# A change to a kernel

A Trainium2 kernel in Tile. Each change is traced through the code before it is run; then its result is given, and at the end why.

## The inputs

From the reference program:

~~~python
D_MODEL = 1024
BATCH = 1
SEQ = 256
DEPTH = 2
D_MIX = D_MODEL
CONV_WIDTH = D_MIX // 4
CONV_GROUPS = 4
CONV_K = 31
MLA_HEADS = 8
MLA_NOPE = 64
MLA_ROPE = 32
MLA_QK = MLA_NOPE + MLA_ROPE
MLA_V = 64
MLA_WIDTH = MLA_HEADS * MLA_V
Q_LORA = 768
KV_LORA = 256
ROPE_THETA = 10000.0
Q_BLOCK = 128
SG_WIDTH = D_MIX - CONV_WIDTH - MLA_WIDTH
SG_HEADS = 4
SG_HEAD_DIM = SG_WIDTH // SG_HEADS
SG_CHUNK = 128
IN_SIZES = (CONV_WIDTH, CONV_WIDTH, CONV_WIDTH,
            Q_LORA, KV_LORA, MLA_ROPE, MLA_WIDTH,
            SG_WIDTH, SG_WIDTH, SG_WIDTH)
IN_COLS = 3 * CONV_WIDTH + Q_LORA + KV_LORA + MLA_ROPE + MLA_WIDTH + 3 * SG_WIDTH
EPS = 1e-6
N_MIXERS = 2
N_A_LAYERS = (DEPTH + N_MIXERS - 1) // N_MIXERS
N_B_LAYERS = DEPTH // N_MIXERS
HG_HEADS = 8
HG_DK = D_MODEL // HG_HEADS
HG_DV = D_MODEL // HG_HEADS
HG_CHUNK = 128
LRU_WIDTH = D_MODEL
LRU_BLOCKS = 4
LRU_BW = LRU_WIDTH // LRU_BLOCKS
CONV_W = 4
CONV_LEFT = 2
LRU_C = 8.0
PEER_HEADS = 8
PEER_NKEYS = 128
def setup_inputs(seed=0):
    out = dict(first_inputs(seed))
    for name, value in second_inputs(seed + 1).items():
        if name != "x":
            out[name + "_2"] = value
    return out
def setup_inputs(seed=0):
    import zlib
    import numpy as np
    out = dict(_drawn_inputs(seed))
    spreads = {}
    factors = {'conv_b': 4.064,
     'conv_ln_g': 3.832,
     'conv_ln_b': 7.373,
     'conv_pw_b': 5.03,
     'q_norm_g': 3.666,
     'qk_q_g': 3.71,
     'qk_k_g': 4.058,
     'sg_ln_g': 8.0,
     'sg_ln_b': 8.0,
     'norm_g_2': 5.044,
     'hg_norm_g_2': 8.0,
     'lru_conv_b_2': 2.864,
     'lru_b_a_2': 41.224,
     'lru_b_x_2': 32.484,
     'final_g_2': 8.646}
    for name, (base, spread) in spreads.items():
        noise = np.random.default_rng([zlib.crc32(name.encode()), seed]).standard_normal(out[name].shape)
        drawn = base * np.exp(spread * noise) if base else spread * noise
        out[name] = __import__('jax').numpy.asarray(drawn.astype(out[name].dtype))
    for name, factor in factors.items():
        out[name] = (out[name] * factor).astype(out[name].dtype)
    return out
~~~

## The kernel

This version passes the check below. Parts that the changes do not touch are left out, as marked.

~~~python
import numpy as np
import concourse.bass as bass
import concourse.bacc as _bacc
import concourse.tile as tile
from concourse import mybir
from concourse.bass_utils import run_bass_kernel_spmd as _run
F32 = mybir.dt.float32
U32 = mybir.dt.uint32
F32R = mybir.dt.float32r
U8 = mybir.dt.uint8
BF16 = mybir.dt.bfloat16
AF = mybir.ActivationFunctionType
ALU = mybir.AluOpType
AX = mybir.AxisListType
P = 128
S = 256
D = 1024
# ... lines 18 to 20 left out
HG_LEVELS = (128, 64, 32, 16, 8, 4, 2, 1)
# ... lines 22 to 27 left out
def _offsets(spec, base=0, layers=1):
    off, at = {}, base
# ... lines 30 to 47 left out
def _pack(i):
# ... lines 49 to 54 left out
        for c0, n in W1_GROUPS:
# ... lines 56 to 77 left out
    a["hgout"] = _groups(i["hg_w_out_2"][0], ((0, 512), (512, 512)))
    a["lruin"] = _groups(i["lru_w_in_2"][0], [(512 * n, 512) for n in range(4)])
    a["lruout"] = _groups(i["lru_w_out_2"][0], ((0, 512), (512, 512)))
# ... lines 81 to 103 left out
    half = 16
# ... lines 105 to 112 left out
class Kernel:
# ... lines 114 to 120 left out
        self.ps = pool("ps", 4, space=bass.MemoryType.PSUM)
        self.acc = pool("acc", 4, space=bass.MemoryType.PSUM)
    def t(self, pool, shape, name, dt=F32, **k):
        return pool.tile(list(shape), dt, name=name, **k)
    def psum(self, shape=(P, 512), name="ps"):
        n = int(np.prod(shape[1:]))
        x = self.ps.tile([P, 512], F32, name="ps")
        x = x[:shape[0], :n]
        if len(shape) == 2:
            return x
        if len(shape) == 3:
            return x.rearrange("p (a b) -> p a b", a=shape[1])
        return x.rearrange("p (a b c) -> p a b c", a=shape[1], b=shape[2])
    def w(self, name, off, n, k=8):
        per = min(k, SLOT // n)
        out = []
        for c in range(0, k, per):
            m = min(per, k - c)
            x = self.wp.tile([P, SLOT], F32, name="w")
            self.nc.sync.dma_start(x[:, :m * n], self.A[name][:, off + c * n:off + (c + m) * n])
            out += [x[:, i * n:(i + 1) * n] for i in range(m)]
        return out
    def pow(self, out, in_, scale, expo):
        nc = self.nc
        nc.gpsimd.tensor_scalar(out, in_, float(scale), EPS, op0=ALU.mult, op1=ALU.add)
# ... lines 146 to 148 left out
        nc.gpsimd.tensor_tensor(out, out, e.to_broadcast(list(out.shape)), op=ALU.pow)
    def rstd(self, out, in_, n):
        self.pow(out, in_, 1.0 / n, self.mhalf)
# ... lines 152 to 170 left out
        self.hT = self.t(k, (P, 8, S), "hT")
# ... lines 172 to 174 left out
    def broadcast_row(self, pool, name, at, n, tile_name):
        x = self.t(pool, (P, n), tile_name)
        r = self.A[name]
        self.nc.scalar.dma_start(x, bass.AP(tensor=r.tensor, offset=r.offset + at, ap=[[0, P], [1, n]]))
        return x
    def ada(self, pool, n):
# ... lines 181 to 183 left out
        cond = self.broadcast_row(pool, "crow", 0, D, "crow")
        nc.scalar.activation(cond, cond, AF.Silu)
        for l, j in self.ada_todo[:n]:
            w = self.t(pool, (P, D), "adaw", bufs=2)
            nc.sync.dma_start(w, self.A[f"ada{l}"][:, j * D:(j + 1) * D])
            junk = self.t(pool, (P, D), "adaj", BF16)
            nc.vector.scalar_tensor_tensor(junk, w, 1.0, cond, op0=ALU.mult, op1=ALU.mult,
                                           accum_out=self.mod[l][:, j:j + 1])
# ... lines 192 to 194 left out
    def ada_done(self, l):
        nc, m = self.nc, self.mod[l]
        b0 = C2["b_ada_2"] + l * 48
        nc.vector.tensor_tensor(m, m, self.cols[:, b0:b0 + 48], op=ALU.add)
        for h in range(2):
            sc = m[:, 24 * h + 8:24 * h + 16]
            g0 = C2["norm_g_2"] + l * 16 + h * 8
            nc.vector.scalar_tensor_tensor(sc, sc, 1.0, self.cols[:, g0:g0 + 8], op0=ALU.add, op1=ALU.mult)
    def gate_rows(self, pool, l, h):
        nc = self.nc
        g = self.t(pool, (P, D), "gate")
        for n in range(2):
            ps = self.psum((P, 4, P))
            for j in range(4):
                c = 24 * h + 16 + 4 * n + j
                nc.tensor.matmul(ps[:, j], self.mod[l][:, c:c + 1].to_broadcast([P, P]), self.ident,
                                 start=True, stop=True)
            nc.scalar.activation(g[:, n * 512:(n + 1) * 512].rearrange("p (j f) -> p j f", j=4), ps, AF.Copy)
        return g
    def col(self, name, j, layer=None):
        at = (C1[(name, layer)] if layer is not None else C2[name]) + j
        return self.cols[:, at:at + 1]
    def row(self, name, n, layer):
        at = R1[(name, layer)] - R1[("conv_pw_b", layer)]
        return self.rows[:, at:at + n]
    def rms_x(self, pool, b):
        nc = self.nc
        rs = self.t(pool, (P, 1), "rs", bufs=2)
        junk = self.t(pool, (P, D), "junk", BF16)
# ... lines 224 to 237 stand in the diff
                elif shift:
                    nc.vector.tensor_scalar(o, ps[:, j], scale(c), shift(c), op0=ALU.mult, op1=ALU.add)
                else:
                    nc.vector.tensor_scalar(o, ps[:, j], scale(c), None, op0=ALU.mult)
    def norm_hT(self, pool, scale, shift=None):
        for b in range(2):
# ... lines 244 to 250 stand in the diff
        k = src.shape[1]
        for j in range(0, nblk, 2):
            m = min(2, nblk - j)
            ps = self.psum((P, 2, S))
            for a in range(m):
                for c in range(k):
                    nc.tensor.matmul(ps[:, a], w[c][:, n0 + (j + a) * P:n0 + (j + a + 1) * P], src[:, c],
                                     start=c == 0, stop=c == k - 1)
            yield j, m, ps
    def proj(self, ps, w, n0, n, b, src=None, start=True, stop=True):
        src = self.hT[:, :, b * P:(b + 1) * P] if src is None else src
        k = src.shape[1]
# ... lines 263 to 275 stand in the diff
        if gain is None:
            nc.vector.tensor_tensor(xs, ps, xs, op=ALU.add)
        else:
            tmp = self.t(self.gp, (P, 512), "addx")
            nc.vector.tensor_tensor(tmp, ps, gain[:, n * 512:(n + 1) * 512], op=ALU.mult)
            nc.vector.tensor_tensor(xs, tmp, xs, op=ALU.add)
    def first_layer(self, l):
        nc, tc = self.nc, self.tc
        with tc.tile_pool(name=f"l{l}", bufs=1) as pl, tc.tile_pool(name=f"m{l}", bufs=2) as pm:
            offs, o = [], 0
            for _, n in W1_GROUPS:
                offs.append(o)
                o += 8 * n
            W = lambda g: self.w(f"win{l}", offs[g], W1_GROUPS[g][1])
            self.norm_hT(pl, lambda c: self.col("norm_g", c, l))
            n_row = R_FINAL // 2
            self.rows = self.broadcast_row(pl, "rows", l * n_row, n_row, "rows")
            y = self.t(pl, (P, 2, D), "y")
            cT = self.t(pl, (P, 8, S), "cT")
            pss = self.acc.tile([P, 4, P], F32, name="acc")
            for g in range(2):
                w = W(g)
                for j, m, ps in self.proj_T(w, 0, 4):
                    sq = self.t(pm, (P, 2, S), "sq")
                    nc.scalar.activation(sq, ps, AF.Square)
                    for a in range(m):
                        f = 4 * g + j + a
                        gain = self.col("q_norm_g", f, l) if f < 6 else self.col("kv_norm_g", f - 6, l)
                        nc.vector.tensor_scalar(cT[:, f], ps[:, a], gain, None, op0=ALU.mult)
                        for b in range(2):
                            nc.tensor.matmul(pss[:, (0 if f < 6 else 2) + b], sq[:, a, b * P:(b + 1) * P],
                                             self.ones[:, :P], start=f == 0 and b == 0, stop=f == 7 and b == 1,
                                             skip_group_check=True)
            wm = self.t(pl, (P, 1024), "wm")
            nc.sync.dma_start(wm, self.A[f"wmid{l}"][:, 6656:7680])
            cr = self.t(pl, (P, 4), "cr")
            nc.vector.tensor_copy(cr, pss[:, :, 0])
            self.rstd(cr[:, 0:2], cr[:, 0:2], 768)
            self.rstd(cr[:, 2:4], cr[:, 2:4], 256)
# ... lines 315 to 317 left out
            pa, pg = [ps for _, _, ps in self.proj_T(w, 0, 4)]
            sg = self.t(pl, (P, 2, S), "sg")
            nc.scalar.activation(sg, pg, AF.Sigmoid)
# ... lines 321 to 324 left out
            for b in range(2):
                ps = self.psum((P, 288))
                self.proj(ps, w, 0, 288, b)
# ... lines 328 to 330 left out
            pu = []
            w = W(3)
            for b in range(2):
                ps = self.psum((P, 512))
                self.proj(ps, w, 0, 512, b)
                pu.append(ps)
            sgu = self.sgu(l, pl, pm, wm, pu)
            sc, rl = self.scores(pl, pm, qT, kT)
            cv = self.conv(l, pl, yp)
            self.ada(pl, 48)
            z = self.t(pl, (P, 2, 768), "z")
            for g, c0, n in ((4, 0, 512), (6, 512, 256)):
                w = W(g)
                for b in range(2):
# ... lines 345 to 370 stand in the diff
        for nm in ("qk_q_g", "qk_k_g"):
            for h in range(2):
                g = self.row(nm, 96, l)[:, 64 + 16 * h:80 + 16 * h][:, None].to_broadcast([P, 2, 16])
                for tn, tab in (("c", self.cos), ("s", self.sin)):
                    x = self.t(pl, (P, 2, 16), f"rt_{nm}_{tn}{h}")
                    nc.vector.tensor_tensor(x, tab, g, op=ALU.mult)
                    tabs[nm, tn, h] = x
        def rope(out, src, nm, b, n):
            bc = lambda x: x[:, b][:, None].to_broadcast([P, n, 16])
            r = [self.t(pm, (P, 8, 16), f"r{i}")[:, :n] for i in range(4)]
            lo, hi = src[:, :, :16], src[:, :, 16:]
            nc.vector.tensor_tensor(r[0], lo, bc(tabs[nm, "c", 0]), op=ALU.mult)
            nc.vector.tensor_tensor(r[1], hi, bc(tabs[nm, "s", 1]), op=ALU.mult)
            nc.vector.tensor_tensor(r[2], lo, bc(tabs[nm, "s", 0]), op=ALU.mult)
            nc.vector.tensor_tensor(r[3], hi, bc(tabs[nm, "c", 1]), op=ALU.mult)
            nc.vector.tensor_tensor(out[:, :, :16], r[0], r[1], op=ALU.subtract)
            nc.vector.tensor_tensor(out[:, :, 16:], r[2], r[3], op=ALU.add)
        krr = self.t(pl, (P, 2, 32), "krr")
        krs = self.t(pl, (P, 2), "krs")
        for b in range(2):
            rope(krr[:, b][:, None], kr[:, b][:, None], "qk_k_g", b, 1)
            j = self.t(pm, (P, 32), "krj")
            nc.scalar.activation(j, kr[:, b], AF.Square, accum_out=krs[:, b:b + 1])
# ... lines 394 to 398 left out
        for b in range(2):
            cs = lambda c: cT[:, c, b * P:(b + 1) * P]
            q = self.t(pm, (P, 8, 96), "q")
            for n in range(2):
                ps = self.psum((P, 384))
# ... lines 404 to 406 left out
                nc.scalar.activation(q[:, 4 * n:4 * n + 4], ps.rearrange("p (a b) -> p a b", a=4), AF.Copy,
                                     scale=cr[:, b:b + 1])
            k = self.t(pm, (P, 8, 96), "k")
            for n in range(2):
                ps = self.psum((P, 512))
# ... lines 412 to 415 left out
                nc.scalar.activation(k[:, 4 * n:4 * n + 4, :64], kv[:, :, :64], AF.Copy, scale=cr[:, 2 + b:3 + b])
                nc.scalar.activation(v[:, b, 4 * n:4 * n + 4], kv[:, :, 64:], AF.Copy, scale=cr[:, 2 + b:3 + b])
            sq = self.t(pm, (P, 8, 96), "sq8", bufs=1)
            ssq = self.t(pm, (P, 2, 8), "ssq")
            nc.vector.tensor_tensor(sq, q, q, op=ALU.mult)
            nc.vector.tensor_reduce(ssq[:, 0], sq, axis=AX.X, op=ALU.add)
            sk = self.t(pm, (P, 8, 64), "sk8", bufs=1)
# ... lines 423 to 428 left out
            bc = lambda i, n: ssq[:, i, :, None].to_broadcast([P, 8, n])
# ... lines 430 to 434 left out
            for src, dst, gn, at in ((q, qT, "gq", b), (k, kT, "gk", 1 - b)):
                for n in range(2):
# ... lines 437 to 439 left out
                    if n:
                        nc.scalar.activation(dst[:, 4 * n:4 * n + 4, at], ps, AF.Copy,
                                             scale=self.col(gn, 0, l)[:96])
# ... lines 443 to 446 left out
    def scores(self, pl, pm, qT, kT):
        nc = self.nc
        scale = 96.0 ** -0.5
        sc = self.t(pl, (P, 8, 3, P), "sc")
        rl = self.t(pl, (P, 8, 2), "rl")
        mask3 = self.mask[:, None].to_broadcast([P, 2, P])
        for h in range(8):
# ... lines 454 to 463 left out
            nc.scalar.activation(sc[:, h, 0], sc[:, h, 0], AF.Exp, scale=scale, bias=nm[:, 0:1],
                                 accum_out=rl[:, h, 0:1])
            nc.scalar.activation(sc[:, h, 1:], sc[:, h, 1:], AF.Exp, scale=scale, bias=nm[:, 1:2],
                                 accum_out=rl[:, h, 1:2])
        nc.vector.reciprocal(rl, rl)
        return sc, rl
    def values(self, pm, sc, rl, v, y):
        nc = self.nc
        po = [[self.acc.tile([P, 4, P], F32, name="acc") for _ in range(2)] for _ in range(2)]
        for h in range(8):
            ps = self.psum((P, 3, P))
            for a in range(3):
                nc.tensor.transpose(ps[:, a], sc[:, h, a], self.ident)
            pT = self.t(pm, (P, 3, P), "pT")
            if h % 2:
                nc.scalar.activation(pT, ps, AF.Copy)
            else:
                nc.vector.tensor_copy(pT, ps)
            vv = [v[:, b, h - h % 2:h - h % 2 + 2].rearrange("p a d -> p (a d)") for b in range(2)]
            o = [po[b][h // 4][:, h % 4] for b in range(2)]
            nc.tensor.matmul(o[0], pT[:, 0], vv[0], start=True, stop=True)
            nc.tensor.matmul(o[1], pT[:, 1], vv[1], start=True, stop=False)
            nc.tensor.matmul(o[1], pT[:, 2], vv[0], start=False, stop=True)
        for b in range(2):
            yv = y[:, b, 256:768].rearrange("p (h d) -> p h d", h=8)
            for g in range(2):
                for e in range(2):
                    hs = slice(4 * g + e, 4 * g + 4, 2)
                    nc.vector.tensor_tensor(yv[:, hs], po[b][g][:, e::2, e * 64:(e + 1) * 64],
                                            rl[:, hs, b:b + 1].to_broadcast([P, 2, 64]), op=ALU.mult)
    def conv(self, l, pl, yp):
        nc = self.nc
        cv = self.t(pl, (P, 2, S), "cv")
        o = [None, None]
        for j in range(31):
            for f in range(2):
                dst = cv[:, f] if j == 30 else self.t(pl, (P, S), f"cvb{f}", bufs=2)
# ... lines 501 to 508 left out
    def conv_out(self, l, pl, cv, wm, y):
        nc = self.nc
        om = self.t(pl, (P, P), "om")
        nc.vector.memset(om, 1.0 / 256)
        ps = self.psum((P, S))
        for f in range(2):
            nc.tensor.matmul(ps, om, cv[:, f], start=f == 0, stop=f == 1)
        sq = self.t(pl, (P, 2, S), "cvs")
        for f in range(2):
            nc.vector.scalar_tensor_tensor(cv[:, f], ps, -1.0, cv[:, f], op0=ALU.mult, op1=ALU.add)
            nc.scalar.activation(sq[:, f], cv[:, f], AF.Square)
        ps = self.psum((P, 2, P))
        for b in range(2):
            for f in range(2):
                nc.tensor.matmul(ps[:, b], sq[:, f, b * P:(b + 1) * P], om, start=f == 0, stop=f == 1)
        rs = self.t(pl, (P, 2), "cvr")
        nc.vector.tensor_copy(rs, ps[:, :, 0])
        self.rstd(rs, rs, 1)
        ps = self.psum((P, 2, P))
        for b in range(2):
            nc.tensor.matmul(ps[:, b], rs[:, b:b + 1].to_broadcast([P, P]), self.ident, start=True, stop=True)
        cz = self.t(pl, (P, 2, S), "cz")
        for f in range(2):
            nc.vector.tensor_tensor(cv[:, f], ps.rearrange("p a b -> p (a b)"), cv[:, f], op=ALU.mult)
            nc.scalar.activation(cz[:, f], cv[:, f], AF.Silu, scale=self.col("conv_ln_g", f, l),
                                 bias=self.col("conv_ln_b", f, l))
        for b in range(2):
            ps = self.psum((P, 256))
            for f in range(2):
                nc.tensor.matmul(ps, cz[:, f, b * P:(b + 1) * P], wm[:, f * 256:(f + 1) * 256],
                                 start=f == 0, stop=f == 1)
            nc.vector.tensor_tensor(y[:, b, :256], ps, self.row("conv_pw_b", 256, l), op=ALU.add)
    def sgu(self, l, pl, pm, wm, pu):
        nc = self.nc
        ws = self.t(pl, (P, 4, P), "ws")
        nc.gpsimd.affine_select(ws, wm[:, 512:].rearrange("p (g t) -> p g t", g=4), pattern=[[0, 4], [1, P]],
                                compare_op=ALU.is_ge, fill=0.0, base=0, channel_multiplier=-1)
        us, gs = [], []
        for b in range(2):
            u = self.t(pm, (P, 256), "u")
            g = self.t(pm, (P, 256), "g")
            mu = self.t(pm, (P, 2), "mu")
            nc.scalar.activation(u, pu[b][:, :256], AF.Gelu_apprx_tanh)
            nc.scalar.activation(g, pu[b][:, 256:], AF.Gelu_apprx_tanh, accum_out=mu[:, 0:1])
            nc.vector.tensor_scalar(mu[:, 0:1], mu[:, 0:1], -1.0 / 256, None, op0=ALU.mult)
            nc.vector.tensor_scalar(g, g, mu[:, 0:1], None, op0=ALU.add)
            junk = self.t(pl, (P, D), "junk", BF16)
            nc.scalar.activation(junk[:, :256], g, AF.Square, accum_out=mu[:, 1:2])
            self.rstd(mu[:, 1:2], mu[:, 1:2], 256)
            nc.vector.scalar_tensor_tensor(g, g, mu[:, 1:2], self.row("sg_ln_g", 256, l), op0=ALU.mult, op1=ALU.mult)
            nc.vector.tensor_tensor(g, g, self.row("sg_ln_b", 256, l), op=ALU.add)
            us.append(u)
            gs.append(g)
        def mix(y):
            for b in range(2):
                ps = self.psum((P, 4, P))
                for h in range(4):
                    nc.tensor.matmul(ps[:, h], ws[:, h], gs[b][:, (h // 2) * P:(h // 2 + 1) * P], start=True, stop=True)
                for h in range(4):
                    nc.vector.scalar_tensor_tensor(y[:, b, 768 + h * 64:768 + (h + 1) * 64],
                                                   ps[:, h, (h % 2) * 64:(h % 2 + 1) * 64],
                                                   self.col("sg_b", h, l), us[b][:, h * 64:(h + 1) * 64],
                                                   op0=ALU.add, op1=ALU.mult)
        return mix
# ... lines 573 to 575 left out
    def hgrn(self):
        nc, tc, A = self.nc, self.tc, self.A
        with tc.tile_pool(name="hg", bufs=1) as pl, tc.tile_pool(name="hgm", bufs=2) as pm:
            self.gp = pm
            self.mod_hT(pl, 0, 0)
            gate = self.gate_rows(pl, 0, 0)
            lb = self.t(pl, (P, 8), "lb")
            oml = self.t(pl, (P, 8), "oml")
            raw = self.cols[:, C2["hg_lb_2"]:C2["hg_lb_2"] + 8]
            nc.vector.tensor_tensor(lb, raw, raw, op=ALU.subtract)
            nc.scalar.activation(lb, lb, AF.Exp)
            nc.vector.reciprocal(oml, lb)
            nc.vector.tensor_tensor(lb, lb, oml, op=ALU.mult)
            nc.vector.tensor_tensor(lb, lb, lb, op=ALU.subtract)
            nc.vector.tensor_scalar(oml, lb, -1.0, 1.0, op0=ALU.mult, op1=ALU.add)
            self.levels = self.t(pl, (P, 8, P), "levels", U8)
            lv = self.t(pl, (P, 2, D), "hv")
            nc.sync.dma_start(lv[:, 0], A["consts"][:, K_LEV:K_LEV + 8 * P])
# ... lines 594 to 686 stand in the diff
                    for tb in range(2):
# ... lines 688 to 709 stand in the diff
            self.gp = pm
            self.mod_hT(pl, 1, 0)
            gate = self.gate_rows(pl, 1, 0)
            lam = self.cols[:, C2["lru_lam_2"]:C2["lru_lam_2"] + 16]
            spc = self.t(pl, (P, 16), "spc")
            tmp = self.t(pl, (P, 16), "spt")
            nc.scalar.activation(spc, lam, AF.Abs)
            nc.scalar.activation(spc, spc, AF.Exp, scale=-1.0)
            nc.scalar.activation(spc, spc, AF.Ln, bias=1.0)
            nc.vector.tensor_scalar(tmp, lam, -1.0, 0.0, op0=ALU.mult, op1=ALU.max)
            nc.vector.tensor_tensor(spc, spc, tmp, op=ALU.add)
            nc.vector.tensor_scalar(spc, spc, -8.0, None, op0=ALU.mult)
            xp = self.t(pl, (P, 8, S + 4), "xp")
            nc.gpsimd.memset(xp[:, :, 0:2], 0.0)
            nc.gpsimd.memset(xp[:, :, S + 2:], 0.0)
            yg = self.t(pl, (P, 8, S), "yg")
            xc = self.t(pl, (P, 8, S), "xc")
            for n in range(4):
                w = self.w("lruin", n * 4096, 512)
                for j, m, ps in self.proj_T(w, 0, 4):
                    f = 4 * n + j
                    if n < 2:
                        nc.scalar.activation(xp[:, f:f + 2, 2:2 + S], ps, AF.Copy)
                        for a in range(2):
                            c = f + a
                            for t in range(4):
                                wc = self.col("lru_conv_w_2", t * 8 + c)
                                if t == 0:
                                    nc.vector.tensor_scalar(xc[:, c], xp[:, c, 0:S], wc,
                                                            self.col("lru_conv_b_2", c), op0=ALU.mult, op1=ALU.add)
                                else:
                                    nc.vector.scalar_tensor_tensor(xc[:, c], xp[:, c, t:t + S], wc, xc[:, c],
# ... lines 742 to 783 stand in the diff
        for p in range(2):
            s = sc[:, p]
            s2 = self.t(pm, (P, P), "s2")
            nc.vector.max(tv[:, h, p, :8], s)
            nc.vector.max_index(ti[:, p, :8], tv[:, h, p, :8], s)
            nc.vector.match_replace(s2, tv[:, h, p, :8], s, -3e38)
            nc.vector.max(tv[:, h, p, 8:], s2)
            nc.vector.max_index(ti[:, p, 8:], tv[:, h, p, 8:], s2)
        nc.gpsimd.tensor_copy(tif[:, h], ti)
        cand = self.t(pm, (P, 16, 16), "cand")
        nc.vector.tensor_tensor(cand, tv[:, h, 0, :, None].to_broadcast([P, 16, 16]),
                                tv[:, h, 1, None, :].to_broadcast([P, 16, 16]), op=ALU.add)
        s = cand.rearrange("p a b -> p (a b)")
# ... lines 797 to 802 left out
    def topk_slots(self, b, pm, tif, ts, tp, outT):
# ... lines 804 to 807 left out
        nc.vector.tensor_tensor(w, ts, ts[:, :, 0:1].to_broadcast([P, 8, 16]), op=ALU.subtract)
        nc.scalar.activation(w, w, AF.Exp)
        nc.vector.tensor_reduce(sm, w, axis=AX.X, op=ALU.add)
        nc.vector.reciprocal(sm, sm)
        nc.vector.tensor_tensor(w, w, sm[:, :, None].to_broadcast([P, 8, 16]), op=ALU.mult)
        ids = []
        for half in range(2):
            pi = self.t(pm, (P, 8, 16), "pi", U32)
            if half == 0:
# ... lines 817 to 821 left out
            oh = self.t(pm, (P, 8, 16, 16), "oh", bufs=1)
            nc.vector.tensor_tensor(oh, pf[:, :, :, None].to_broadcast([P, 8, 16, 16]),
                                    iota16[:, None, None].to_broadcast([P, 8, 16, 16]), op=ALU.is_equal)
            nc.gpsimd.tensor_tensor(oh, oh, tif[:, :, half, None, :].to_broadcast([P, 8, 16, 16]), op=ALU.mult)
            idt = self.t(pm, (P, 8, 16), f"id{half}")
            nc.vector.tensor_reduce(idt, oh, axis=AX.X, op=ALU.add)
            ids.append(idt)
        ps = self.psum((P, 3, P))
        for k, src in enumerate((w, ids[0], ids[1])):
            nc.tensor.transpose(ps[:, k], src.rearrange("p h k -> p (h k)"), self.ident)
        nc.scalar.activation(outT[:, :3, b * P:(b + 1) * P], ps, AF.Copy)
        nc.scalar.activation(outT[:, 3, b * P:(b + 1) * P], ps[:, 1], AF.Copy, scale=-1.0)
    def peer(self, l):
# ... lines 835 to 838 left out
        with tc.tile_pool(name=f"pe{l}", bufs=1) as pl:
# ... lines 840 to 853 left out
            with tc.tile_pool(name=f"ph{l}", bufs=1) as pt:
                self.mod_hT(pt, l, 1)
            with tc.tile_pool(name=f"pt{l}", bufs=1) as pt, tc.tile_pool(name=f"pn{l}", bufs=2) as pn:
# ... lines 857 to 861 left out
                sc = [self.t(pt, (P, 16, P), f"sc{b}") for b in range(2)]
# ... lines 863 to 882 left out
                for b in range(2):
# ... lines 884 to 889 left out
                    for t0 in range(b * P, (b + 1) * P, 16):
                        st = self.t(pn, (P, 8, 16, 16), "st")
# ... lines 892 to 908 left out
                            ps = self.acc.tile([P, 4, 8, 16], F32, name="acc")
# ... lines 910 to 916 left out
            with tc.tile_pool(name=f"po{l}", bufs=2) as po:
                self.gp = po
                gate = self.gate_rows(pl, l, 1)
# ... lines 920 to 935 left out
                acc = [[self.t(self.acc, (P, 512), "acc") for _ in range(2)] for _ in range(2)]
# ... lines 937 to 965 left out
    def final(self, out):
        nc = self.nc
        with self.tc.tile_pool(name="fin", bufs=1) as pl:
# ... lines 969 to 975 left out
def body(nc, tc, A, out, stages=ALL):
    from contextlib import ExitStack
    with ExitStack() as ctx:
        k = Kernel(nc, tc, A, ctx)
        k.setup()
        for s in stages:
            if s in ("l0", "l1"):
                k.first_layer(int(s[1]))
            if s in ("hg", "lru", "p0", "p1") and k.ada_todo:
                with tc.tile_pool(name="ada", bufs=1) as pa:
# ... lines 986 to 1004 left out
~~~

## The check

Each version is built for the chip and then run in the instruction-level simulator with its race detector on. The run must end, and the outputs must be finite and agree with the reference within bounds. A version can fail by a data race, a semaphore race, a deadlock, NaN or inf, wrong values, a read of memory that it has not written, or a refusal by the build. The simulator fills memory that was never written with NaN and refuses most reads of bytes that still belong to an earlier tile. Tile gives a tile its slot at its first write; tiles of one tag take their slots in the order in which the code first writes them, while other ready work may be reordered; a deadlock over slots is found when the kernel is built.

## Change 1, to the kernel above

~~~diff
--- before.py
+++ after.py
@@ -224,14 +224,15 @@
         nc.scalar.activation(junk, self.x[:, b], AF.Square, accum_out=rs)
         self.rstd(rs, rs, D)
         return rs
-    def transposed(self, src, dst, b, scale, shift=None):
-        nc = self.nc
-        for c4 in range(0, 8, 4):
-            ps = self.psum((P, 4, P))
-            for j in range(4):
+    def transposed(self, src, dst, scale, shift=None, c0=0, n=8):
+        nc = self.nc
+        for c4 in range(0, n, 4):
+            m = min(4, n - c4)
+            ps = self.psum((P, m, P))
+            for j in range(m):
                 nc.tensor.transpose(ps[:, j], src[:, (c4 + j) * P:(c4 + j + 1) * P], self.ident)
-            for j in range(4):
-                c = c4 + j
+            for j in range(m):
+                c = c0 + c4 + j
                 o = dst[:, c]
                 if j % 2:
                     nc.scalar.activation(o, ps[:, j], AF.Identity, scale=scale(c), bias=shift(c) if shift else 0.0)
@@ -244,7 +245,7 @@
             rs = self.rms_x(pool, b)
             xn = self.t(pool, (P, D), "xn", bufs=2)
             self.nc.vector.tensor_scalar(xn, self.x[:, b], rs, None, op0=ALU.mult)
-            self.transposed(xn, self.hT[:, :, b * P:(b + 1) * P], b, scale, shift)
+            self.transposed(xn, self.hT[:, :, b * P:(b + 1) * P], scale, shift)
     def proj_T(self, w, n0, nblk, src=None):
         nc = self.nc
         src = self.hT if src is None else src
@@ -263,13 +264,22 @@
         for c in range(k):
             self.nc.tensor.matmul(ps, src[:, c], w[c][:, n0:n0 + n],
                                   start=start and c == 0, stop=stop and c == k - 1)
-    def out_proj(self, name, yT, gain=None):
+    def out_proj(self, name, yT, order=range(8), last=2, gain=None):
+        nc = self.nc
         ws = [self.w(name, n * 4096, 512) for n in range(2)]
+        acc = [[self.acc.tile([P, 512], F32, name="acc") for _ in range(2)] for _ in range(2)]
+        order = list(order)
+        def mm(c, b, n):
+            nc.tensor.matmul(acc[b][n], yT[b][:, c], ws[n][c], start=c == order[0], stop=c == order[-1])
+        for c in order[:-last]:
+            for b in range(2):
+                for n in range(2):
+                    mm(c, b, n)
         for b in range(2):
             for n in range(2):
-                ps = self.psum((P, 512))
-                self.proj(ps, ws[n], 0, 512, b, yT[b])
-                self.add_x(b, n, ps, gain)
+                for c in order[-last:]:
+                    mm(c, b, n)
+                self.add_x(b, n, acc[b][n], gain)
     def add_x(self, b, n, ps, gain):
         nc = self.nc
         xs = self.x[:, b, n * 512:(n + 1) * 512]
@@ -345,26 +355,25 @@
                     ps = self.psum((P, n))
                     self.proj(ps, w, 0, n, b)
                     nc.scalar.activation(z[:, b, c0:c0 + n], ps, AF.Silu)
-            sgu(y)
-            self.values(pm, sc, rl, v, y)
-            self.conv_out(l, pl, cv, wm, y)
-            yT = []
-            for b in range(2):
-                ss = self.t(pm, (P, 3), "bss")
-                for k, (c0, n) in enumerate(((256, 512), (768, 256), (0, 256))):
+            yT = [self.t(pl, (P, 8, P), "xn", bufs=2) for _ in range(2)]
+            def branch(c0, n):
+                for b in range(2):
                     ys = y[:, b, c0:c0 + n]
                     zs = z[:, b, c0 - 256:c0 - 256 + n] if c0 else zc[:, b]
                     nc.vector.tensor_tensor(ys, ys, zs, op=ALU.mult)
                     junk = self.t(pl, (P, D), "junk", BF16)
-                    nc.scalar.activation(junk[:, :n], ys, AF.Square, scale=float(n) ** -0.5,
-                                         accum_out=ss[:, k:k + 1])
-                self.rstd(ss, ss, 1)
-                for k, (c0, n) in enumerate(((256, 512), (768, 256), (0, 256))):
-                    ys = y[:, b, c0:c0 + n]
-                    nc.vector.tensor_scalar(ys, ys, ss[:, k:k + 1], None, op0=ALU.mult)
-                yT.append(self.t(pl, (P, 8, P), "xn", bufs=2))
-                self.transposed(y[:, b], yT[b], b, lambda c: self.col("branch_norm_g", c, l))
-            self.out_proj(f"wout{l}", yT)
+                    ss = self.t(pm, (P, 1), "bss")
+                    nc.scalar.activation(junk[:, :n], ys, AF.Square, accum_out=ss)
+                    self.rstd(ss, ss, n)
+                    nc.vector.tensor_scalar(ys, ys, ss, None, op0=ALU.mult)
+                    self.transposed(ys, yT[b], lambda c: self.col("branch_norm_g", c, l), None, c0 // P, n // P)
+            sgu(y)
+            branch(768, 256)
+            self.conv_out(l, pl, cv, wm, y)
+            branch(0, 256)
+            self.values(pm, sc, rl, v, y)
+            branch(256, 512)
+            self.out_proj(f"wout{l}", yT, (6, 7, 0, 1, 2, 3, 4, 5), 4)
     def attention_in(self, l, pl, pm, cT, cr, kr):
         nc = self.nc
         tabs = {}
@@ -594,93 +603,97 @@
             nc.vector.tensor_copy(self.levels, lv[:, 0].rearrange("p (a b) -> p a b", a=8))
             v = self.t(pl, (P, 2, D), "hv")
             g = self.t(pl, (P, 2, D), "hgg")
-            o = self.t(pl, (P, 2, D), "ho")
-            for n in range(4):
+            def vg(n):
                 w = self.w("hgin", 8 * 3072 + n * 4096, 512)
                 for b in range(2):
                     ps = self.psum((P, 512))
                     self.proj(ps, w, 0, 512, b)
                     if n < 2:
-                        nc.vector.tensor_copy(v[:, b, n * 512:(n + 1) * 512], ps)
+                        nc.scalar.activation(v[:, b, n * 512:(n + 1) * 512], ps, AF.Copy)
                     else:
                         nc.scalar.activation(g[:, b, (n - 2) * 512:(n - 1) * 512], ps, AF.Silu)
             big, tiny = 2.0 ** 60, 2.0 ** -60
-            for hp in range(4):
+            vw = lambda x, m: x.rearrange("p a s -> p (a s)").rearrange("p (n h m) -> p n h m", h=2, m=m)
+            def project(hp):
                 ws = [self.w("hgin", (2 * hp + a) * 3072, 384) for a in range(2)]
                 pss = []
-                for kind in range(3):
+                for kind in (1, 2, 0):
                     ps = self.acc.tile([P, 2, S], F32, name="acc")
                     for a in range(2):
                         for c in range(8):
                             nc.tensor.matmul(ps[:, a], ws[a][c][:, kind * P:(kind + 1) * P], self.hT[:, c],
                                              start=c == 0, stop=c == 7)
                     pss.append(ps)
-                q = self.t(pm, (P, 2, S), "hq")
-                nc.vector.tensor_copy(q, pss[0])
+                return pss
+            def gates(hp, pss):
                 f = self.t(pm, (P, 2, 2, S), "hf")
                 kk = self.t(pm, (P, 2, 2, S), "hk")
+                lf = self.t(pm, (P, 2, 2, S), "hlf")
+                l2 = self.t(pm, (P, 2, 2, S), "hl2", bufs=1)
+                bE = self.t(pm, (P, 2, 2, S), "hbE")
                 for d in range(2):
-                    nc.scalar.activation(f[:, d], pss[1 + d], AF.Sigmoid)
+                    nc.scalar.activation(f[:, d], pss[d], AF.Sigmoid)
                     for a in range(2):
                         h = 2 * hp + a
                         nc.vector.tensor_scalar(f[:, d, a], f[:, d, a], oml[:, h:h + 1], lb[:, h:h + 1],
                                                 op0=ALU.mult, op1=ALU.add)
-                nc.vector.tensor_scalar(kk, f, -1.0, 1.0, op0=ALU.mult, op1=ALU.add)
-                lf = self.t(pm, (P, 2, 2, S), "hlf")
-                l2 = self.t(pm, (P, 2, 2, S), "hl2")
                 nc.vector.tensor_scalar(lf, f, tiny, None, op0=ALU.max)
                 nc.vector.tensor_scalar(l2, f, big, 1.0, op0=ALU.mult, op1=ALU.min)
                 nc.scalar.activation(lf, lf, AF.Ln)
                 nc.scalar.activation(l2, l2, AF.Ln)
+                q = self.t(pm, (P, 2, S), "hq")
+                nc.scalar.activation(q, pss[2], AF.Copy)
+                nc.gpsimd.tensor_scalar(kk, f, -1.0, 1.0, op0=ALU.mult, op1=ALU.add)
                 nc.vector.tensor_tensor(lf, lf, l2, op=ALU.add)
-                bE = self.t(pm, (P, 2, 2, S), "hbE")
                 for d in range(2):
                     for a in range(2):
                         nc.vector.tensor_tensor_scan(bE[:, d, a], self.ones, lf[:, d, a], 0.0, op0=ALU.mult,
                                                      op1=ALU.add)
-                nc.vector.tensor_tensor(bE[:, 1], bE[:, 1], lf[:, 1], op=ALU.subtract)
+                nc.gpsimd.tensor_tensor(bE[:, 1], bE[:, 1], lf[:, 1], op=ALU.subtract)
+                return q, f, kk, bE
+            def attend(q, f, kk, bE):
                 bb, ee = bE[:, 0], bE[:, 1]
                 at = self.t(pm, (P, 2, 2, S), "hat")
-                for li, m in enumerate(HG_LEVELS + (0,)):
+                for li, m in ((0, 128), (1, 64), (8, 0), (7, 1), (6, 2), (5, 4), (4, 8), (3, 16), (2, 32)):
+                    qc = self.t(pm, (P, 2, S), "hqc", bufs=3) if m else q
+                    kc = self.t(pm, (P, 2, S), "hkc", bufs=3)
                     if m == 0:
-                        qc = q
-                        kc = self.t(pm, (P, 2, S), "hkc")
-                        nc.vector.tensor_tensor(kc, kk[:, 0], kk[:, 1], op=ALU.add)
+                        nc.gpsimd.tensor_tensor(kc, kk[:, 0], kk[:, 1], op=ALU.add)
+                    elif m == 1:
+                        Q, Kc, q2 = vw(qc, 1), vw(kc, 1), vw(q, 1)
+                        for h in range(2):
+                            nc.vector.tensor_tensor(Q[:, :, h], q2[:, :, h], vw(f[:, 1 - h], 1)[:, :, h], op=ALU.mult)
+                            nc.scalar.activation(Kc[:, :, h], vw(kk[:, h], 1)[:, :, h], AF.Copy)
                     else:
-                        qc = self.t(pm, (P, 2, S), "hqc")
-                        kc = self.t(pm, (P, 2, S), "hkc")
-                        nb = 2 * S // (2 * m)
-                        vw = lambda x: x.rearrange("p a s -> p (a s)").rearrange("p (n h m) -> p n h m", h=2, m=m)
-                        B, E, Q, Kc = vw(bb), vw(ee), vw(qc), vw(kc)
-                        bc = lambda x: x.to_broadcast([P, nb, m])
+                        B, E, Q, Kc = vw(bb, m), vw(ee, m), vw(qc, m), vw(kc, m)
+                        bc = lambda x: x.to_broadcast([P, S // m, m])
                         rb, re = bc(B[:, :, 0, m - 1:m]), bc(E[:, :, 1, 0:1])
+                        nc.vector.tensor_tensor(Kc[:, :, 0], rb, B[:, :, 0], op=ALU.subtract)
+                        nc.vector.tensor_tensor(Kc[:, :, 1], E[:, :, 1], re, op=ALU.subtract)
                         nc.vector.tensor_tensor(Q[:, :, 1], B[:, :, 1], rb, op=ALU.subtract)
                         nc.vector.tensor_tensor(Q[:, :, 0], re, E[:, :, 0], op=ALU.subtract)
-                        nc.vector.tensor_tensor(Kc[:, :, 0], rb, B[:, :, 0], op=ALU.subtract)
-                        nc.vector.tensor_tensor(Kc[:, :, 1], E[:, :, 1], re, op=ALU.subtract)
+                        nc.scalar.activation(kc, kc, AF.Exp)
                         nc.scalar.activation(qc, qc, AF.Exp)
-                        nc.scalar.activation(kc, kc, AF.Exp)
+                        for h in range(2):
+                            nc.gpsimd.tensor_tensor(Kc[:, :, h], Kc[:, :, h], vw(kk[:, h], m)[:, :, h], op=ALU.mult)
                         nc.vector.tensor_tensor(qc, qc, q, op=ALU.mult)
-                        KF, KB = vw(kk[:, 0]), vw(kk[:, 1])
-                        nc.gpsimd.tensor_tensor(Kc[:, :, 0], Kc[:, :, 0], KF[:, :, 0], op=ALU.mult)
-                        nc.gpsimd.tensor_tensor(Kc[:, :, 1], Kc[:, :, 1], KB[:, :, 1], op=ALU.mult)
                     ps = self.psum((P, 2, 2, P))
                     for a in range(2):
                         for sb in range(2):
                             tb = 1 - sb if m == 128 else sb
                             nc.tensor.matmul(ps[:, a, sb], kc[:, a, sb * P:(sb + 1) * P],
                                              qc[:, a, tb * P:(tb + 1) * P], start=True, stop=True)
-                    if m == 128:
-                        nc.vector.tensor_copy(at[:, :, 0, P:], ps[:, :, 0])
-                        nc.vector.tensor_copy(at[:, :, 1, :P], ps[:, :, 1])
-                    else:
-                        mk = self.levels[:, li - 1][:, None].to_broadcast([P, 2, P])
-                        for sb in range(2):
-                            dst = at[:, :, sb, sb * P:(sb + 1) * P]
-                            if li == 1:
-                                nc.vector.tensor_copy(dst, ps[:, :, sb])
-                            else:
-                                nc.vector.copy_predicated(dst, mk, ps[:, :, sb])
+                    mk = self.levels[:, max(li, 1) - 1][:, None].to_broadcast([P, 2, P])
+                    for sb in range(2):
+                        tb = 1 - sb if m == 128 else sb
+                        dst = at[:, :, sb, tb * P:(tb + 1) * P]
+                        if li < 2:
+                            nc.scalar.activation(dst, ps[:, :, sb], AF.Copy)
+                        else:
+                            nc.vector.copy_predicated(dst, mk, ps[:, :, sb])
+                return at
+            oT = [self.t(pl, (P, 8, P), f"oT{b}") for b in range(2)]
+            def values(hp, at):
                 po = self.psum((P, 2, 2, P))
                 for a in range(2):
                     h = 2 * hp + a
@@ -688,22 +701,29 @@
                         for sb in range(2):
                             nc.tensor.matmul(po[:, tb, a], at[:, a, sb, tb * P:(tb + 1) * P],
                                              v[:, sb, h * P:(h + 1) * P], start=sb == 0, stop=sb == 1)
-                nc.scalar.activation(o[:, :, hp * 256:(hp + 1) * 256],
-                                     po.rearrange("p t a d -> p t (a d)"), AF.Copy)
-            ss = self.t(pl, (P, 2, 8), "hss")
-            for b in range(2):
-                sq = self.t(pl, (P, D), "hsq")
-                nc.vector.tensor_tensor(sq, o[:, b], o[:, b], op=ALU.mult)
-                nc.vector.tensor_reduce(ss[:, b], sq.rearrange("p (h d) -> p h d", h=8), axis=AX.X, op=ALU.add)
-            self.rstd(ss, ss, P)
-            oT = []
-            for b in range(2):
-                nc.vector.tensor_tensor(o[:, b], o[:, b], g[:, b], op=ALU.mult)
-                ov = o[:, b].rearrange("p (h d) -> p h d", h=8)
-                nc.vector.tensor_tensor(ov, ov, ss[:, b, :, None].to_broadcast([P, 8, P]), op=ALU.mult)
-                oT.append(self.t(pl, (P, 8, P), "xn", bufs=2))
-                self.transposed(o[:, b], oT[b], b, lambda c: self.col("hg_norm_g_2", c))
-            self.out_proj("hgout", oT, gate)
+                sq = self.t(pm, (P, 2, 2, P), "hsq")
+                ss = self.t(pm, (P, 2, 2), "hss")
+                o = self.t(pm, (P, 2, 2, P), "ho")
+                nc.scalar.activation(sq, po, AF.Square)
+                nc.vector.tensor_reduce(ss, sq, axis=AX.X, op=ALU.add)
+                self.rstd(ss, ss, P)
+                gp = g[:, :, hp * 256:(hp + 1) * 256].rearrange("p t (a d) -> p t a d", a=2)
+                nc.vector.tensor_tensor(o, po, gp, op=ALU.mult)
+                nc.vector.tensor_tensor(o, o, ss[:, :, :, None].to_broadcast([P, 2, 2, P]), op=ALU.mult)
+                for b in range(2):
+                    self.transposed(o[:, b].rearrange("p a d -> p (a d)"), oT[b],
+                                    lambda c: self.col("hg_norm_g_2", c), None, 2 * hp, 2)
+            pss = project(0)
+            for hp in range(4):
+                st = gates(hp, pss)
+                at = attend(*st)
+                if hp < 3:
+                    pss = project(hp + 1)
+                    vg(hp)
+                    if hp == 0:
+                        vg(3)
+                values(hp, at)
+            self.out_proj("hgout", oT, gain=gate)
     def lru(self):
         nc, tc = self.nc, self.tc
         with tc.tile_pool(name="lr", bufs=1) as pl, tc.tile_pool(name="lrm", bufs=2) as pm:
@@ -742,42 +762,51 @@
                                                                    op0=ALU.mult, op1=ALU.add)
                     else:
                         nc.scalar.activation(yg[:, f - 8:f - 6], ps, AF.Gelu_apprx_tanh)
-            hs = self.t(pl, (P, 8, S), "hs")
-            rr = self.t(pl, (P, 8, S), "rr")
-            ig = self.t(pl, (P, 8, S), "ig")
-            th = self.t(pl, (P, 8, S), "th")
-            for d in range(2):
-                for n in range(4):
-                    w = self.w("lruax", (d * 4 + n) * 1024, 256, 4)
-                    for kind, dst, bn in ((0, rr, "lru_b_a_2"), (1, ig, "lru_b_x_2")):
-                        ps = self.psum((P, 2, S))
-                        for j in range(2):
-                            for c in range(2):
-                                nc.tensor.matmul(ps[:, j], w[kind * 2 + c][:, j * P:(j + 1) * P], xc[:, 2 * n + c],
-                                                 start=c == 0, stop=c == 1)
-                        for j in range(2):
-                            f = 2 * n + j
-                            nc.scalar.activation(dst[:, f], ps[:, j], AF.Sigmoid, bias=self.col(bn, d * 8 + f))
-                for f in range(8):
-                    nc.vector.tensor_scalar(rr[:, f], rr[:, f], spc[:, d * 8 + f:d * 8 + f + 1], None, op0=ALU.mult)
-                nc.scalar.activation(th, rr, AF.Tanh, scale=-1.0)
-                nc.scalar.activation(rr, rr, AF.Exp)
-                sqa = self.t(pl, (P, 8, S), "sqa")
-                nc.vector.tensor_tensor(sqa, rr, rr, op=ALU.mult)
-                nc.vector.scalar_tensor_tensor(th, sqa, 1.0, th, op0=ALU.add, op1=ALU.mult)
-                nc.scalar.activation(th, th, AF.Sqrt)
-                nc.gpsimd.tensor_tensor(ig, ig, xc, op=ALU.mult)
-                nc.vector.tensor_tensor(th, th, ig, op=ALU.mult)
-                for f in range(8):
-                    if d == 0:
-                        nc.vector.tensor_tensor_scan(hs[:, f], rr[:, f], th[:, f], 0.0, op0=ALU.mult, op1=ALU.add)
-                    else:
-                        r2 = self.t(pm, (P, S), "r2")
-                        nc.vector.tensor_tensor_scan(r2[:, ::-1], rr[:, f, ::-1], th[:, f, ::-1], 0.0, op0=ALU.mult,
-                                                     op1=ALU.add)
-                        nc.vector.tensor_tensor(hs[:, f], hs[:, f], r2, op=ALU.add)
-            nc.vector.tensor_tensor(hs, hs, yg, op=ALU.mult)
-            self.out_proj("lruout", [hs[:, :, b * P:(b + 1) * P] for b in range(2)], gate)
+            hs = [self.t(pl, (P, 8, P), f"hs{b}") for b in range(2)]
+            for half in range(2):
+                dirs = []
+                f0 = 4 * half
+                for d in range(2):
+                    rr = self.t(pl, (P, 4, S), "rr", bufs=3)
+                    ig = self.t(pl, (P, 4, S), "ig", bufs=3)
+                    for n in range(2 * half, 2 * half + 2):
+                        w = self.w("lruax", (d * 4 + n) * 1024, 256, 4)
+                        for kind, dst, bn in ((0, rr, "lru_b_a_2"), (1, ig, "lru_b_x_2")):
+                            ps = self.psum((P, 2, S))
+                            for j in range(2):
+                                for c in range(2):
+                                    nc.tensor.matmul(ps[:, j], w[kind * 2 + c][:, j * P:(j + 1) * P],
+                                                     xc[:, 2 * n + c], start=c == 0, stop=c == 1)
+                            for j in range(2):
+                                f = 2 * n + j
+                                nc.scalar.activation(dst[:, f - f0], ps[:, j], AF.Sigmoid,
+                                                     bias=self.col(bn, d * 8 + f))
+                    dirs.append((rr, ig))
+                for d, (rr, ig) in enumerate(dirs):
+                    th = self.t(pl, (P, 4, S), "th", bufs=2)
+                    for f in range(4):
+                        k = d * 8 + f0 + f
+                        nc.vector.tensor_scalar(rr[:, f], rr[:, f], spc[:, k:k + 1], None, op0=ALU.mult)
+                    nc.scalar.activation(th, rr, AF.Tanh, scale=-1.0)
+                    nc.scalar.activation(rr, rr, AF.Exp)
+                    sqa = self.t(pl, (P, 4, S), "sqa")
+                    nc.gpsimd.tensor_tensor(ig, ig, xc[:, f0:f0 + 4], op=ALU.mult)
+                    nc.vector.tensor_tensor(sqa, rr, rr, op=ALU.mult)
+                    nc.vector.scalar_tensor_tensor(th, sqa, 1.0, th, op0=ALU.add, op1=ALU.mult)
+                    nc.scalar.activation(th, th, AF.Sqrt)
+                    nc.vector.tensor_tensor(th, th, ig, op=ALU.mult)
+                    dirs[d] = (rr, th)
+                for f in range(4):
+                    (a0, b0), (a1, b1) = dirs
+                    r = self.t(pm, (P, 2, S), "lr")
+                    nc.vector.tensor_tensor_scan(r[:, 0], a0[:, f], b0[:, f], 0.0, op0=ALU.mult, op1=ALU.add)
+                    nc.vector.tensor_tensor_scan(r[:, 1, ::-1], a1[:, f, ::-1], b1[:, f, ::-1], 0.0, op0=ALU.mult,
+                                                 op1=ALU.add)
+                    nc.vector.tensor_tensor(r[:, 0], r[:, 0], r[:, 1], op=ALU.add)
+                    for b in range(2):
+                        s = slice(b * P, (b + 1) * P)
+                        nc.vector.tensor_tensor(hs[b][:, f0 + f], r[:, 0, s], yg[:, f0 + f, s], op=ALU.mult)
+            self.out_proj("lruout", hs, last=4, gain=gate)
     def topk_head(self, b, h, sc, pm, tv, tif, ts, tp):
         nc = self.nc
         ti = self.t(pm, (P, 2, 16), "ti", U32)
~~~

### Trace

1. Hunks in order.
 - `transposed`: drops `b`, adds `c0`, `n`; takes a PSUM tile of m blocks, indexes `dst[:, c]` with c = c0+c4+j.
 - `norm_hT`: call adapted.
 - `out_proj`: four "acc" banks, chunk `order`, `last`; `gain` now stands behind them in the argument list.
 - `first_layer`: two "xn" tiles; `branch(c0, n)` per mixer; "bss" shrinks to (P, 1).
 - `hgrn` head: v and g projections become `vg(n)`; `project`, `gates`, `attend` replace the loop body; tags hl2 (bufs 1), hqc and hkc (bufs 3); level order changed.
 - `hgrn` tail: `values(hp, at)` with hsq, hss, ho in `pm`, oT0/oT1 in `pl`; a new driver loop.
 - `lru`: split into two halves; tags rr and ig (bufs 3), th (2), sqa, lr, hs0/hs1.

2. `transposed`. Full call: n=8, c4=0 and 4, m=4, c=0..7, as before. `branch(768, 256)`: c0=6, n=2, so one pass with m=2; `src[:, j*P:(j+1)*P]` lies inside a 256-wide `ys`, and c=6, 7. `branch(256, 512)`: c0=2, c=2..5. `branch(0, 256)`: c=0, 1. All eight chunks of yT are written once. `shift` is passed as None in position, so `bias` is 0.0 and the vector branch uses one scalar. The index arithmetic holds.

3. Branch numerics. Before: Square with scale n^-0.5, then `rstd(ss, ss, 1)`. Now: plain Square, then `rstd(ss, ss, n)`, which scales by 1/n. That is the same mean plus EPS. `zs` is z at c0-256: 512 for 768, 0 for 256; z's two groups fill 0..511 and 512..767. `sgu(y)` writes y 768.., `conv_out` writes 0..255, `values` writes 256..767, each ahead of its branch. Equivalent.

4. `out_proj`. Can the four "acc" tiles starve? The pool has 4 banks. In `first_layer` the previous four are `po` of `values`, last read by the `tensor_tensor` into `yv`, all of which come before the matmuls that need yT chunks 2..5. The first matmuls use c=6, 7, 0, 1 and must wait for those banks, but the reads of `po` depend on nothing in `out_proj`. No cycle. Does start clear another group? Each accumulator is [P, 512] F32, 2 KiB, its own bank. The Trainium skill says a first matmul clears the written bits of its whole bank on the quadrants it writes, so interleaving the four is safe. `start=c == order[0]` is c=6, `stop` is c=5: one of each per bank. Holds for `range(8)` with last=2 and last=4 too. `gain=gate` is given by keyword in both later calls.

5. `gates` and `project`. Order `(1, 2, 0)`: pss[0] is kind 1, pss[1] kind 2, pss[2] the query. `gates` reads `pss[d]` for d=0, 1 and `pss[2]` for q: consistent. Three of four acc banks are held; `project(hp+1)` is issued after `gates(hp)` read all three. The Pool instructions there read or write f, lf, bE, kk in SBUF only, so the rule against PSUM on that engine is kept.

6. `attend`, first trip (0, 128): `vw(x, 128)` gives n=2, h=2; S//m=2 blocks match. The `tb = 1 - sb` destinations are `at[:, :, 0, P:]` and `at[:, :, 1, :P]`, as before. Second trip (1, 64): plain copy fills both diagonal blocks, so later predicated writes land on written bytes. Third trip (8, 0): levels[7], qc is q. Fourth (7, 1): levels[6]; the old factor for half 0 was exp(E1-E0). With E the exclusive backward sum, that is lf of direction 1 at half 0, which is `f[:, 1]`; half 1 gives `f[:, 0]`. The code's `1 - h` matches, and the K factor is exp(0)=1, so a copy of `kk[:, h]`. Last trip (2, 32): levels[1], S//m=8 blocks. The masks are indexed per level, so order among them does not matter, as long as they come after trip two. Correct.

7. Driver loop and `vg`. Who writes v and g, and when? `vg(n)`: n=0 writes v 0..511; n=1 writes v 512..1023; n=2 writes `g[:, b, 0:512]`, from `(n - 2) * 512:(n - 1) * 512`; n=3 writes `g[:, b, 512:1024]`.
 - hp=0: `vg(0)`, then `if hp == 0: vg(3)`. Written so far: v 0..511 and g 512..1023. Then `values(0, at)`: h=0, 1 read v 0..255, written. `gp = g[:, :, hp * 256:(hp + 1) * 256]` is g 0..255.
 - hp=1: `vg(1)`; `values(1)` reads v 256..511 and g 256..511.
 - hp=2: `vg(2)` writes g 0..511; `values(2)` reads v 512..767, g 512..767, both written.
 - hp=3: no `vg`; `values(3)` reads v and g 768..1023, written.

8. So is there any earlier writer of g 0..511? The tile "hgg" has bufs=1 and is taken once; the old loop over n=0..3 that filled all of it before the heads is removed, and the only writer is `vg`. `nc.vector.tensor_tensor(o, po, gp, op=ALU.mult)` at hp=0 and hp=1 therefore reads bytes of g that no instruction has yet written in this tile. Can scheduling save it? The write from `vg(2)` is later in the code than the read, so Tile tracks it as a write after a read and holds it behind. The order is fixed, so this is not a race. The slot itself exists, because `vg(3)` wrote the other half first. The bytes read are never written, or still an earlier pool's data: either refused outright, or NaN or leftover data carried into o, then oT and x.

9. `values` otherwise: `po` fills one bank; hss is (P, 2, 2) reduced over the last axis, rstd over P; gating after the sum of squares keeps the old order. `transposed` with c0=2*hp, n=2 fills oT chunks 2hp, 2hp+1.

10. `lru`. rr bufs 3: two live per half, the third lets the next half begin. th bufs 2 holds both directions until the scans; `dirs[d] = (rr, th)`. `f - f0` runs 0..3 for n in {0, 1} and {2, 3}. `k = d*8 + f0 + f` matches spc. hs[b] chunk f0+f covers 0..7. The reverse scan writes `r[:, 1, ::-1]`. No fault here.

11. Weighing. Hunks one to four and the LRU keep their values. The certain fault is in `hgrn`: the first half of the gate g is read by `values(0)` and `values(1)` before `vg(2)` produces it at hp=2, on every schedule. It is met as a read of unwritten or foreign bytes; NaN or wrong values in the output would be the consequence if that read were let through. The forecast is G, with E as the nearest alternative.

Verdict before the run: it reads memory that it has not written, or goes out of bounds (chance of passing: 3 in 100).

### Result

The version read memory that it had not written, or went out of bounds.

~~~text
RuntimeError: Attempt to read data for sbuf tensor hgg_2632 (id: 600) accessed memory that's potentially conflicting with
  - cT_1376 (line 124, 
~~~

## Trying a fix

Steps 7 and 8 found it. The message's `hgg_2632` (id 600) is `g`, whose columns 0..511 `values(0)` reads before `vg(2)`; `cT_1376`, from line 124, is an earlier tile conflicting there. The list is cut. `vg(2)` must come at hp=0 and `vg(3)` at hp=2.

~~~diff
--- before.py
+++ after.py
@@ -720,7 +720,7 @@
                 if hp < 3:
                     pss = project(hp + 1)
-                    vg(hp)
+                    vg((0, 1, 3)[hp])
                     if hp == 0:
-                        vg(3)
+                        vg(2)
                 values(hp, at)
             self.out_proj("hgout", oT, gain=gate)
~~~

Before `values(0)` the code now writes v and g 0..511; `vg(1)` and `vg(3)` supply v and g 512..1023 before `values(2)`. Each group is still projected once, with the same number of weight and PSUM tiles, so no space is added. The remaining risk is a fault further on, in the new LRU, that the refused read hid; the trace found none. Chance of passing: 88 in 100.

The patched version passed the check.

The run confirms the new order of the `vg` calls in the simulator; the patched version was not run on a chip. The patch cures the fault and gives up nothing but `vg(3)`'s earlier place. "whose columns 0..511 `values(0)` reads" is false: it reads 0..255, and `values(1)` reads 256..511. "must come" is false of `vg(3)`: it could stay at hp=0 beside `vg(2)`.

## Why change 1 failed

The rule that decides the case, that the simulator refuses most reads of bytes that still belong to an earlier tile, comes from the check's description. Before the change, `for n in range(4):` filled all of `v` and `g` ahead of the loop over the heads, so no reader could come first. By the code, a chip would be harmed too: it would gate with leftover data in half of the columns (not run).

The trace in hindsight. The forecast was right, and by the right cause. Steps 7 and 8 decided it, and they hold: the hand run of `vg` per `hp`, then the absence of any other writer of `g`. Step 8 left open "never written, or still an earlier pool's data"; the message settles that for the refused read as the second. The clearance of `out_proj`, `branch`, `attend` and the LRU is borne out by the patched version, which keeps them and passed the simulator check as a whole. Steps 3 and 9 use `rstd`, whose `pow` is left out in part, but the finding does not rest on it. Step 6 names E wrongly: the scan runs forward and `lf[:, 1]` is then subtracted, so E is the exclusive forward sum of direction 1. That is why E1-E0 is `lf` at half 0, and the step's conclusion about `f[:, 1]` stands.

To carry over. When a change splits one loop that filled a tile into calls spread among its readers, tabulate for each trip which columns are written and which are read, and confirm that the columns each reader takes are written earlier in the code.
